# A change to a kernel

A Trainium2 kernel in raw Bass. Each change is traced through the code before it is run; then its result is given, and at the end why.

## The inputs

From the reference program:

~~~python
D_MODEL = 1024
BATCH = 1
SEQ = 256
DEPTH = 2
GRID_W = 64
MEM_LEN = 256
HEAD_DIM = 64
DA_HEADS = 4
DA_VDIM = 2 * HEAD_DIM
DA_QK = DA_HEADS * 2 * HEAD_DIM
DA_V = DA_HEADS * DA_VDIM
Q_BLOCK = 128
NA_HEADS = 8
NA_W = NA_HEADS * HEAD_DIM
NA_WIN_ROWS = 8
NA_WIN_COLS = 16
NA_QCOLS = 16
NA_KCOLS = 32
SC_W = 512
SC_K = 3
N_BRANCH = 3
BRANCH_W = 512
IN_SPLITS = (DA_QK, DA_QK, DA_V, NA_W, NA_W, NA_W, SC_W, SC_W, SC_W, N_BRANCH * D_MODEL)
IN_COLS = 7680
XA_HEADS = 4
XA_DIM = D_MODEL // XA_HEADS
D_FF = 2816
FFN_K = 3
ROPE_THETA = 10000.0
LN_EPS = 1e-5
D_MIX = D_MODEL
GLA_HEADS = 4
GLA_DK = 64
GLA_DV = 128
GLA_QK = GLA_HEADS * GLA_DK
GLA_WIDTH = GLA_HEADS * GLA_DV
GLA_LOWRANK = 16
GLA_TAU = 16.0
GLA_CHUNK = 64
SSD_HEADS = 8
SSD_HEADDIM = 64
SSD_WIDTH = SSD_HEADS * SSD_HEADDIM
SSD_GROUPS = 2
SSD_STATE = 64
SSD_BC = SSD_GROUPS * SSD_STATE
SSD_CONV = 4
SSD_CONV_DIM = SSD_WIDTH + 2 * SSD_BC
SSD_CHUNK = 128
D_FF_2 = 3584
N_EXPERTS = 8
TOP_K = 2
EPS = 1e-6
def setup_inputs(seed=0):
    out = dict(first_inputs(seed))
    for name, value in second_inputs(seed + 1).items():
        if name != "x":
            out[name + "_2"] = value
    return out
def setup_inputs(seed=0):
    import zlib
    import numpy as np
    out = dict(_drawn_inputs(seed))
    spreads = {}
    factors = {'lam_q1': 3.766,
     'lam_q2': 4.191,
     'lam_k2': 5.825,
     'subln_g': 8.0,
     'rpb': 8.0,
     'ffn_conv_b': 7.385,
     'norm1_w_2': 3.745,
     'gla_a_b_2': 5.076,
     'gla_norm_w_2': 8.0,
     'conv_b_2': 6.269,
     'ssd_norm_w_2': 26.762,
     'norm2_w_2': 3.473,
     'final_norm_w_2': 23.072,
     'd_skip_2': 30.057}
    for name, (base, spread) in spreads.items():
        noise = np.random.default_rng([zlib.crc32(name.encode()), seed]).standard_normal(out[name].shape)
        drawn = base * np.exp(spread * noise) if base else spread * noise
        out[name] = __import__('jax').numpy.asarray(drawn.astype(out[name].dtype))
    for name, factor in factors.items():
        out[name] = (out[name] * factor).astype(out[name].dtype)
    return out
~~~

## The kernel

This version passes the check below. Parts that the changes do not touch are left out, as marked.

~~~python
import math
from contextlib import ExitStack, contextmanager
import numpy as np
import concourse.bass as bass
from concourse import mybir
F32 = mybir.dt.float32
F32R = mybir.dt.float32r
ALU = mybir.AluOpType
ACT = mybir.ActivationFunctionType
AX = mybir.AxisListType
P = 128
TOK = 256
D = 1024
KD = D // P
# ... lines 15 to 17 left out
CH = 2048
CW = CH // KD
FF1, FF2 = 2816, 3584
EXPERTS = 8
EC = 512
ETILES = EC // P
WK = CH // EC
STEPS = FF2 // EC
DEPTH_HI = 4
# ... lines 27 to 30 left out
FIRST = {(kind, s): 2 * n for n, (kind, s) in enumerate(EXPERT_PARTS)}
# ... lines 32 to 37 left out
class Follow:
    def __init__(self, eng, own, given=()):
        self.eng, self.own, self.last = eng, own, own
        self.here, self.followed = {s.name: 1 for s in given}, set()
    def now(self, sem):
        return self.here.get(sem.name, 0)
    def bump(self, sem, by=1):
        self.followed.add(sem.name)
        self.here[sem.name] = self.here.get(sem.name, 0) + by
    def next(self, sem, by=1):
        self.bump(sem, by)
        return self.now(sem)
    def count(self, sem):
        self.last = sem if sem is not None else self.own
        self.bump(self.last)
        return self.last
    @contextmanager
    def trip(self, per):
        start = dict(self.here)
        yield
        wrong = {s: self.here.get(s, 0) - start.get(s, 0) for s in set(self.here) | set(per)
                 if s in self.followed and per.get(s, 0) != self.here.get(s, 0) - start.get(s, 0)}
        if wrong:
            BAD.append((per, wrong))
        for s in set(per) - self.followed:
            self.here[s] = start.get(s, 0) + per[s]
# ... lines 64 to 71 left out
LAYER1 = {
# ... lines 73 to 76 left out
    "bank_full3": 15, "bank_full4": 12, "bank_full5": 11, "bank_full6": 14, "bank_full7": 14, "bias_in": 256,
# ... lines 78 to 84 stand in the diff
    "up_full1": 5, "var_ready": 3, "vector_step": 164, "w_loaded0": 240, "w_loaded1": 240, "w_loaded3": 256,
    "w_loaded4": 256, "w_used0": 21, "w_used1": 21, "w_used2": 6, "w_used3": 21, "w_used4": 21, "w_used5": 5,
    "x_hi_ready": 12, "x_lo_ready": 12, "x_pieces": 6, "x_ready": 3,}
LAYER1B = {
# ... lines 89 to 92 left out
    "bank_full3": 15, "bank_full4": 12, "bank_full5": 11, "bank_full6": 14, "bank_full7": 14, "bias_in": 256,
# ... lines 94 to 100 stand in the diff
    "up_full1": 5, "var_ready": 3, "vector_step": 160, "w_loaded0": 240, "w_loaded1": 240, "w_loaded3": 256,
# ... lines 102 to 119 stand in the diff
        io[n] for n in ("w_in", "w_branch", "w_mix_out", "xa_q", "xa_kv", "xa_o", "ffn_w_in", "ffn_w_out"))
    with ExitStack() as ctx:
        def sb(name, *shape, dt=F32):
            return ctx.enter_context(nc.sbuf_tensor(name, [P, *shape], dt))
        def in_scope(scope, name, *shape, dt=F32):
            return scope.enter_context(nc.sbuf_tensor(name, [P, *shape], dt))
        def sem(name):
            return ctx.enter_context(nc.semaphore(name))
        def tiles(ap, k):
            return ap.rearrange("p (k t) -> p k t", k=k)
        def spread(ap, k):
            return ap.rearrange("p (o t) -> p o t", o=1).broadcast_to([P, k, ap.shape[1]])
        with ExitStack() as twin:
            ring_low = in_scope(twin, "ring_low", 6, CH, dt=F32R)
        ring_head = sb("ring_head", 6, CH)
        xT = sb("xT", KD, TOK)
# ... lines 136 to 176 left out
        with ExitStack() as loads:
# ... lines 178 to 189 left out
            with ExitStack() as mixer:
                qa, ka, qb, gb, gc, hc = (in_scope(mixer, n, 4, TOK) for n in ("qa", "ka", "qb", "gb", "gc", "hc"))
                va, vb = (in_scope(mixer, n, 2, 512) for n in ("va", "vb"))
# ... lines 193 to 199 stand in the diff
        xe_hi, xe_lo = (sb(n, KD, P, dt=F32R) for n in ("xe_hi", "xe_lo"))
        eact_hi, eact_lo = (sb(n, ETILES, P, dt=F32R) for n in ("eact_hi", "eact_lo"))
        highs = [chunk_high[:, :], ring_low[:, 5, :], ring_low[:, 2, :]]
# ... lines 203 to 207 left out
        def ring(s):
            return ring_head[:, s, :] if s < 6 else ring_tail[:, s - 6, :]
# ... lines 210 to 213 left out
        eps1, eps2, one = (const[:, c:c + 1] for c in (C_EPS1, C_EPS2, C_ONE))
        banks = ctx.enter_context(nc.psum_tensor("bank", [P, 8, 512], F32))
        bank = [banks[:, b, :] for b in range(8)]
# ... lines 217 to 240 left out
        w_used = [sem(f"w_used{s}") for s in range(6)]
        bank_full = [sem(f"bank_full{b}") for b in range(8)]
        bank_free = [sem(f"bank_free{b}") for b in range(8)]
        tensor_step, vector_step, scalar_step, pool_step = (sem(n + "_step") for n in ("tensor", "vector", "scalar", "pool"))
        inputs_in, mem_in, par_in, bias_in, par2_in = (sem(n) for n in ("inputs_in", "mem_in", "par_in", "bias_in", "par2_in"))
        windows_out, const_in = sem("windows_out"), sem("const_in")
        x_ready, y_ready, mean_ready, centred = sem("x_ready"), sem("y_ready"), sem("mean_ready"), sem("centred")
        x_pieces, y_pieces = sem("x_pieces"), sem("y_pieces")
        squares_ready, var_ready, std_ready = sem("squares_ready"), sem("var_ready"), sem("std_ready")
        summed, added, inv_ready, scaled = (sem(n) for n in ("summed", "added", "inv_ready", "scaled"))
        answer_ready = sem("answer_ready")
        mixer_in, peak_ready, exp_ready, probs_ready = (
            sem("mixer_in"), sem("peak_ready"), sem("exp_ready"), sem("probs_ready"))
        heads_ready, merged_ready, lam_dot, lam_exp = sem("heads_ready"), sem("merged_ready"), sem("lam_dot"), sem("lam_exp")
        sub_squares, sub_std, gates_ready = sem("sub_squares"), sem("sub_std"), sem("gates_ready")
        cond_ready = sem("cond_ready")
        gate_full, up_full, conv_ready, silu_ready, act_ready = (
            [sem(f"{n}{i}") for i in range(2)] for n in ("gate_full", "up_full", "conv_ready", "silu_ready", "act_ready"))
        ada_loaded = [sem(f"ada_loaded{s}") for s in range(SLOTS - 6)]
# ... lines 260 to 266 stand in the diff
            "part_hi", "part_done", "gate_silu", "turn_ready", "turned", "eact_hi_ready", "eact_ready"))
        gather_full, gather_hi, gather_free = sem("gather_full"), sem("gather_hi"), sem("gather_free")
        ffn_summed, out_done = sem("ffn_summed"), sem("out_done")
# ... lines 270 to 291 left out
        def gate_rows(k):
            n, br = (k - 12) // 3, (2, 0, 1)[(k - 12) % 3]
            return 8 * br + 2 * n
        def kpn(w):
            return w.rearrange("(k p) n -> p k n", p=P)
        cuts = [[(c, CW)] for c in (2064, 2320, 2576)] + [[(1536, 16), (2832, 8)]] + [[(c, CW)] for c in (0, 256, 512, 768, 1552, 1808, 1024, 1280)]
# ... lines 298 to 345 stand in the diff
            held = {}
            for dst, src in ((yT, kpn(io["xT"])), (eln[:, :], io["eln"]), (const[:, 0:C_ROT], io["const"][:, 0:C_ROT]),
                             (const[:, C_HALF:C_ALL], io["const"][:, C_HALF:C_ALL])):
                sp.dma_start(dst, src).then_inc(inputs_in, 16)
            def load(pieces, s, loaded=w_loaded, apart=None):
                sp.wait_ge(w_used[s], f.now(w_used[s]))
                f.bump(w_used[s])
                if s in held:
                    sp.wait_ge(chunk_done, held.pop(s))
                pieces = pieces if isinstance(pieces, list) else [pieces]
                k, n = pieces[0].shape[1], sum(piece.shape[2] for piece in pieces) if apart is None else NARROW
                dst = tiles(ring(s)[:, 0:k * n], k)
                at = 0
# ... lines 359 to 371 stand in the diff
                    for k in range(24):
                        parts.append((w_in[l], 6 + k if k < 12 else 18 + gate_rows(k) // 2))
# ... lines 374 to 376 left out
                    for i, (w, c) in enumerate(parts):
                        load(kpn(w)[:, :, c * CW:(c + 1) * CW], SLOT_OF[i % 4])
                        if (l, i) == (0, 1):
                            sp.dma_start(const[:, C_ROT:C_HALF], io["const"][:, C_ROT:C_HALF]).then_inc(const_in, 16)
# ... lines 381 to 387 stand in the diff
                for n in range(4):
                    load(kpn(io["w_out_2"][l])[:, :, n * CW:(n + 1) * CW], mixer_place(l, len(cuts) + n)[1])
                done = mixer_place(l, 0)[0]
                held.update({2: done + (15, 14)[l], 5: done + (14, 15)[l]})
                names = [("ffn_w_gate_2", "ffn_w_up_2", "ffn_w_down_2"), ("moe_w_gate_2", "moe_w_up_2", "moe_w_down_2")][l]
# ... lines 393 to 399 stand in the diff
                        for e in range(EXPERTS):
                            for c, (kind, step, i) in enumerate(PARTS):
                                w = {"gate": wg, "up": wu, "down": wd}[kind]
                                load(tiles(w[e, 2 * step + i], 2 if kind == "down" else WK), c % 6, ffn_loaded)
                    def answer(turns):
                        for q in range(4):
                            sp.wait_ge(answer_ready, 4 * turns + q + 1)
                            sp.dma_start(kpn(io["out"])[:, 2 * q:2 * q + 2, :], yT[:, 2 * q:2 * q + 2, :]).then_inc(out_done, 16)
                    experts()
                    answer(0)
                    sp.wait_ge(crowd_ready, f.next(crowd_ready))
                    with sp.If(sp.value_load(crowded[0:1, 0:1], min_val=0, max_val=1) > 0):
                        experts()
                        answer(1)
                        sp.wait_ge(out_done, 128)
# ... lines 415 to 462 left out
        def _(pe):
            f = Follow(pe, tensor_step, free)
            spent = []
            def mm(out, lhsT, rhs, start, stop, done=None, **kw):
                ins = nc.tensor.matmul(out, lhsT, rhs, start=start, stop=stop, **kw)
                if done is not None:
                    ins.then_inc(f.count(done), 1)
                elif spent:
                    ins.then_inc(f.count(w_used[spent.pop()]), 1)
# ... lines 472 to 483 left out
            def three(b, i, x, k=KD, turned=False, order=None, before=None, mixer=False):
# ... lines 485 to 490 left out
                for n, (p, t, j) in enumerate(order):
# ... lines 492 to 497 left out
                    else:
                        end = n == len(order) - 1
# ... lines 500 to 503 left out
            def three_normed(b, i, mixer=False):
                def before(p, t, j):
                    ready = (x_hi_ready, x_lo_ready, None)[p]
# ... lines 507 to 551 left out
            def turn_probs(u, n):
# ... lines 553 to 557 left out
# ... lines 558 to 610 stand in the diff
                mean_piece(q)
            norm_var()
            for l in range(DEPTH):
                with f.trip(LAYERS[l]):
# ... lines 615 to 747 left out
                    folds = range(12 * l, 12 * l + 12)
# ... lines 749 to 755 stand in the diff
                        mean_piece(q, 3)
                    modulation(2, folds[8:10], 12 * l)
                    norm_var(idle=(0, 8), rest=lambda: modulation(2, folds[10:12], 12 * l, True))
            for l in range(DEPTH):
# ... lines 760 to 891 left out
                def out_part(n, tops):
# ... lines 893 to 898 left out
                    for t in tops:
                        for j in range(2):
                            for p in range(3):
# ... lines 902 to 904 left out
                                else:
                                    end = last and (t, j, p) == (tops[-1], 1, 2)
# ... lines 907 to 920 left out
                if l == 0:
# ... lines 922 to 928 stand in the diff
# ... lines 929 to 963 left out
                    def widen(e, kind, step, b, fresh=False):
                        for i in range(2):
                            hi, lo = part(e, FIRST[kind, step] + i, WK)
# ... lines 967 to 978 left out
                    def down(e, step):
                        pe.wait_ge(eact_ready, f.next(eact_ready))
                        for i in range(2):
                            tops = range(2 * i, 2 * i + 2)
                            hi, lo = part(e, FIRST["down", step] + i, 2)
                            for t in tops:
                                for x, w, last in ((eact_hi, hi, False), (eact_hi, lo, False), (eact_lo, hi, True)):
                                    for n in range(2):
                                        end = (step, t) == (STEPS - 1, ETILES - 1) and last
                                        mm(bank[4 + n][:, :], x[:, t, :], w[:, t - 2 * i, n * 512:(n + 1) * 512],
                                           (step, t) == (0, 0) and w is hi and x is eact_hi, end,
                                           part_done if last and (t, n) == (tops[-1], 1) else None)
# ... lines 991 to 1053 left out
        def _(dve):
# ... lines 1055 to 1076 left out
            def normed(src, gains, biases=None, halves=(x_hi, x_lo), covered=None):
                hi, lo = halves
# ... lines 1079 to 1106 left out
            def peaks(u, scale, add=None):
# ... lines 1108 to 1112 left out
                else:
                    v.scalar_tensor_tensor(s, pairs(b), -scale, add, ALU.mult, ALU.subtract).then_inc(f.count(bank_free[b]), 1)
                dve.wait_ge(f.last, f.now(f.last))
                v.tensor_reduce(peak[:, b, :], s, AX.X, ALU.min).then_inc(f.count(peak_ready), 1)
            def normalise(u, difference):
# ... lines 1118 to 1127 left out
                    v.scalar_tensor_tensor(p[:, 0, :], p[:, 0, :], total[:, b, 0:1], p[:, 1, :], ALU.mult, ALU.add).then_inc(f.count(probs_ready), 1)
# ... lines 1129 to 1148 stand in the diff
            normed(yT, eln[:, 0:8], eln[:, 8:16], xs)
            low_part(0, 1)
            low_part(0, 2)
            for l in range(DEPTH):
                with f.trip(LAYERS[l]):
                    def mix_lambda():
# ... lines 1155 to 1159 left out
                        v.tensor_reduce(lam[:, 0:2], tiles(scores[:, 0, 0:128], 2), AX.X, ALU.add).then_inc(f.count(lam_dot), 1)
                        dve.wait_ge(lam_exp, f.next(lam_exp))
# ... lines 1162 to 1301 left out
                    for h in range(4):
# ... lines 1303 to 1305 left out
                        v.tensor_tensor(xs[1][:, part, :], pairs(b), xs[0][:, part, :].bitcast(F32), ALU.subtract).then_inc(f.count(bank_free[b]), 1)
# ... lines 1307 to 1309 left out
                    for n in range(4):
                        dve.wait_ge(bank_full[n], f.next(bank_full[n]))
                        residual(n, n, bank_free[n])
# ... lines 1313 to 1321 stand in the diff
                        dve.wait_ge(f.last, f.now(f.last))
                        dve.wait_ge(gate_full[p], f.next(gate_full[p]))
                        g, b = pairs(2 * p), 2 * p
                        for j in range(2):
                            v.tensor_scalar(conva[:, p, j, :], g[:, j, :], ffp[:, 4 * j + 1:4 * j + 2], ffp[:, 4 * j + 3:4 * j + 4],
                                            ALU.mult, ALU.add).then_inc(f.count(vector_step), 1)
                        dve.wait_ge(f.last, f.now(f.last))
                        for j in range(2):
                            v.scalar_tensor_tensor(conva[:, p, j, 1:TOK], g[:, j, 0:TOK - 1], ffp[:, 4 * j:4 * j + 1],
                                                   conva[:, p, j, 1:TOK], ALU.mult, ALU.add).then_inc(f.count(vector_step), 1)
                        dve.wait_ge(f.last, f.now(f.last))
# ... lines 1333 to 1339 stand in the diff
# ... lines 1340 to 1342 left out
                    for n in range(4):
                        dve.wait_ge(ffn_summed, f.next(ffn_summed))
# ... lines 1345 to 1369 left out
            for l in range(DEPTH):
# ... lines 1371 to 1527 left out
                def out_low(t):
                    dve.wait_ge(src_hi, 12 * DEPTH + 2 * l + (1 if t else 2))
                    hi, lo = (out_hi, out_lo) if t else (xs[0][:, 0:4, :], xs[1][:, 0:4, :])
                    v.tensor_tensor(lo[:, :, :], merged[:, t:t + 4, :], hi[:, :, :].bitcast(F32), ALU.subtract).then_inc(src_lo, 1)
# ... lines 1532 to 1539 left out
                for n in range(4):
                    dve.wait_ge(bank_full[n], f.next(bank_full[n]))
                    add_gated(l, 0, n, n, added)
# ... lines 1543 to 1553 stand in the diff
                    for t in range(2):
# ... lines 1555 to 1559 left out
                    v.tensor_tensor(pair[:, 0:2], b2[:, :, 1], b2[:, :, 0], ALU.subtract).then_inc(f.count(route_in), 1)
# ... lines 1561 to 1596 left out
                    def form(c):
                        dve.wait_ge(part_done, c)
                        dve.wait_ge(gate_silu, f.next(gate_silu))
                        v.scalar_tensor_tensor(eact, esilu, share, bank[2], ALU.mult, ALU.mult).then_inc(f.count(turn_ready), 1)
                    def finish():
                        dve.wait_ge(eact_hi_ready, f.next(eact_hi_ready))
                        v.tensor_tensor(eact_lo[:, :, :], both, eact_hi[:, :, :].bitcast(F32), ALU.subtract).then_inc(f.count(eact_ready), 1)
# ... lines 1604 to 1671 left out
                if l == 0:
                    mixer_low(1, 0)
                    mixer_low(1, 1)
                    for n in range(4):
                        dve.wait_ge(ffn_summed, f.next(ffn_summed))
# ... lines 1677 to 1679 left out
        def _(eng):
            f = Follow(eng, scalar_step, free)
            a = nc.scalar
# ... lines 1683 to 1691 stand in the diff
                loads[at] += 16
                eng.wait_ge(w_loaded[at], loads[at])
# ... lines 1694 to 1700 stand in the diff
                loads[at] += 32 if i == 3 else 16
                eng.wait_ge(w_loaded[at], loads[at])
# ... lines 1703 to 1711 stand in the diff
                    ins = a.activation(xT[:, k, :], yT[:, k, :], ACT.Identity, bias=biases[:, k:k + 1])
                ins.then_inc(f.count(x_ready), 1)
            def norm(eps, src, before, each=True, at=4, covered=(None, None), more=False, same=False, between=()):
                if not same:
                    a.preload_act_table(ACT.Sqrt)
                for q in range(4):
                    if q == 0 or each:
                        eng.wait_ge(before, f.next(before))
                    a.activation(squares[:, 2 * q:2 * q + 2, :], src[:, 2 * q:2 * q + 2, :], ACT.Square).then_inc(f.count(squares_ready), 1)
                    for at_piece, hide in between:
                        if at_piece == q:
                            hide()
                if covered[0] is not None:
                    covered[0]()
                eng.wait_ge(var_ready, f.next(var_ready))
                a.activation(std[:, :], bank[at][:, 0:TOK], ACT.Sqrt, bias=eps).then_inc(f.count(std_ready), 1)
                if covered[1] is not None:
                    covered[1]()
                if not more:
                    a.preload_act_table(ACT.Silu if eps is eps2 else ACT.Exp)
            def biased(dst, biases, pieces, done):
                for q in range(4):
# ... lines 1734 to 1736 left out
                    ins.then_inc(f.count(done if q == 3 else pieces), 1)
            def scale_part(n):
                w = tiles(ring_tail[:, n % 3, :], KD)
                eng.wait_ge(ada_loaded[n % 3], 16 * (n // 3 + 1))
# ... lines 1741 to 1767 stand in the diff
# ... lines 1768 to 1785 left out
            for l in range(DEPTH):
                with f.trip(LAYERS[l]):
# ... lines 1788 to 1872 left out
                    def out_high(h):
                        b = 2 + h % 2
                        eng.wait_ge(bank_full[b], f.now(bank_full[b]) + LAYERS[l][f"bank_full{b}"] - 2 + h // 2)
                        a.copy(xs[0][:, 2 * h:2 * h + 2, :], tiles(bank[b][:, :], 2)).then_inc(src_hi, 1)
                    out_high(0)
                    out_high(1)
                    take(7, vb[:, :, CW:2 * CW])
                    high_part(l, 60)
# ... lines 1881 to 1895 stand in the diff
# ... lines 1896 to 1898 left out
                    if l + 1 < DEPTH:
                        biased(xs[0], par[:, A_LNB + 16:A_LNB + 24], x_hi_ready, x_hi_ready)
                        kept(par[:, A_LNB + 16:A_LNB + 24])
# ... lines 1902 to 1907 stand in the diff
                if l == 0:
                    norm(eps2, xT, x_ready, False, same=True)
# ... lines 1910 to 1975 left out
                a.activation(std[:, 4:12], bank[4][:, 0:8], ACT.Sqrt, bias=eps2, scale=1.0 * D // P).then_inc(f.count(normed_std), 1)
                eng.wait_ge(normed_sum, f.next(normed_sum))
                a.activation(std[:, 12:14], bank[2][:, 0:2], ACT.Sqrt, bias=eps2, scale=2.0).then_inc(f.count(normed_std), 1)
                a.preload_act_table(ACT.Silu)
                eng.wait_ge(merged_ready, 2 * l + 1)
                a.copy(out_hi[:, :, :], merged[:, 4:8, :]).then_inc(src_hi, 1)
# ... lines 1982 to 1985 left out
# ... lines 1986 to 1995 stand in the diff
                    def high(e, c, done):
                        if done > 0:
                            eng.wait_ge(part_done, done)
                        eng.wait_ge(ffn_loaded[c % 6], f.next(ffn_loaded[c % 6], 16))
                        a.copy(ew_hi[:, (e * len(PARTS) + c) % DEPTH_HI, :], ring(c % 6)).then_inc(f.count(part_hi), 1)
# ... lines 2001 to 2007 left out
                    def form():
                        a.activation(esilu, bank[0], ACT.Silu).then_inc(f.count(gate_silu), 1)
                    def finish():
                        eng.wait_ge(turned, f.next(turned))
                        a.copy(eact_hi[:, :, :], both).then_inc(f.count(eact_hi_ready), 1)
# ... lines 2013 to 2128 left out
        for at, value in ((B_N1, columns(np.asarray(i["norm1_w_2"])[l])), (B_N2, columns(np.asarray(i["norm2_w_2"])[l])),
                          (B_ADA, columns(np.asarray(i["ada_b_2"])[l])), (B_AB, columns(np.asarray(i["gla_a_b_2"])[l])),
                          (B_GN, columns(np.asarray(i["gla_norm_w_2"])[l])), (B_CW, columns(np.asarray(i["conv_w_2"])[l])),
                          (B_CB, columns(np.asarray(i["conv_b_2"])[l])), (B_DTB, rows(np.asarray(i["dt_bias_2"])[l])),
                          (B_ALOG, rows(np.asarray(i["a_log_2"])[l])),
                          (B_DS, columns(np.repeat(np.asarray(i["d_skip_2"])[l], 64))),
# ... lines 2135 to 2152 left out
~~~

## The check

Each version is built for the chip and then run in the instruction-level simulator with its race detector on. The run must end, and the outputs must be finite and agree with the reference within bounds. A version can fail by a data race, a semaphore race, a deadlock, NaN or inf, wrong values, a read of memory that it has not written, or a refusal by the build. The simulator fills memory that was never written with NaN and refuses most reads of bytes that still belong to an earlier tile.

## Change 1, to the kernel above

~~~diff
--- before.py
+++ after.py
@@ -78,7 +78,7 @@
     "centred": 12, "conv_ready0": 6, "conv_ready1": 5, "down_done": 10, "exp_ready": 20, "ffn_loaded0": 96,
     "ffn_loaded1": 96, "ffn_loaded2": 96, "ffn_loaded3": 80, "ffn_loaded4": 80, "ffn_loaded5": 80, "ffn_summed": 4,
     "fold_step": 0, "folded": 12, "gate_full0": 6, "gate_full1": 5, "gates_ready": 12, "heads_ready": 1,
-    "hi_ready0": 17, "hi_ready1": 16, "inv_ready": 3, "lam_dot": 1, "lam_exp": 1, "mean_ready": 3, "mixer_in": 2,
+    "inv_ready": 3, "lam_dot": 1, "lam_exp": 1, "mean_ready": 3, "mixer_in": 2,
     "mod_ready": 24, "mod_scaled": 24, "par_in": 16, "peak_ready": 20, "probs_ready": 20, "product_ready0": 6,
     "product_ready1": 5, "scalar_step": 2, "scaled": 12, "silu_ready0": 6, "silu_ready1": 5,
     "squares_ready": 12, "src_ready": 5, "std_ready": 3, "sub_squares": 1, "sub_std": 1, "summed": 4, "up_full0": 6,
@@ -94,7 +94,7 @@
     "centred": 12, "conv_ready0": 6, "conv_ready1": 5, "down_done": 10, "exp_ready": 20, "ffn_loaded0": 96,
     "ffn_loaded1": 96, "ffn_loaded2": 96, "ffn_loaded3": 80, "ffn_loaded4": 80, "ffn_loaded5": 80, "ffn_summed": 4,
     "fold_step": 0, "folded": 12, "gate_full0": 6, "gate_full1": 5, "gates_ready": 12, "heads_ready": 1,
-    "hi_ready0": 17, "hi_ready1": 16, "inv_ready": 3, "lam_dot": 1, "lam_exp": 1, "mean_ready": 3, "mixer_in": 2,
+    "inv_ready": 3, "lam_dot": 1, "lam_exp": 1, "mean_ready": 3, "mixer_in": 2,
     "mod_ready": 24, "mod_scaled": 24, "par_in": 16, "peak_ready": 20, "probs_ready": 20, "product_ready0": 6,
     "product_ready1": 5, "scalar_step": 2, "scaled": 12, "silu_ready0": 6, "silu_ready1": 5,
     "squares_ready": 12, "src_ready": 5, "std_ready": 3, "sub_squares": 1, "sub_std": 1, "summed": 4, "up_full0": 6,
@@ -102,18 +102,6 @@
     "w_loaded4": 256, "w_used0": 21, "w_used1": 21, "w_used2": 6, "w_used3": 21, "w_used4": 21, "w_used5": 5,
     "x_hi_ready": 8, "x_lo_ready": 8, "x_pieces": 3, "x_ready": 3,}
 LAYERS = (LAYER1, LAYER1B)
-FFN1_TRIP = {
-    "act_hi_ready0": 1, "act_hi_ready1": 1, "act_ready0": 1, "act_ready1": 1, "conv_ready0": 1, "conv_ready1": 1,
-    "down_done": 2, "ffn_loaded0": 16, "ffn_loaded1": 16, "ffn_loaded2": 16, "ffn_loaded3": 16, "ffn_loaded4": 16,
-    "ffn_loaded5": 16, "gate_full0": 1, "gate_full1": 1, "hi_ready0": 3, "hi_ready1": 3, "product_ready0": 1,
-    "product_ready1": 1, "silu_ready0": 1, "silu_ready1": 1, "up_full0": 1, "up_full1": 1, "vector_step": 12,
-    "w_used0": 1, "w_used1": 1, "w_used2": 1, "w_used3": 1, "w_used4": 1, "w_used5": 1,}
-FFN2_TRIP = {
-    "act_hi_ready0": 1, "act_hi_ready1": 1, "act_ready0": 1, "act_ready1": 1, "down_done": 2, "ffn_loaded0": 16,
-    "ffn_loaded1": 16, "ffn_loaded2": 16, "ffn_loaded3": 16, "ffn_loaded4": 16, "ffn_loaded5": 16, "gate_full0": 1,
-    "gate_full1": 1, "hi_ready0": 3, "hi_ready1": 3, "product_ready0": 1, "product_ready1": 1, "silu_ready0": 1,
-    "silu_ready1": 1, "up_full0": 1, "up_full1": 1, "w_used0": 1, "w_used1": 1, "w_used2": 1, "w_used3": 1,
-    "w_used4": 1, "w_used5": 1,}
 BAD = []
 def program(nc, io):
     w_in, w_branch, w_mix, xa_q, xa_kv, xa_o, ffn_in, ffn_out = (
@@ -193,7 +181,7 @@
                 qhalf = [[in_scope(mixer, f"qhalf{a}{m}", 4, TOK) for m in range(2)] for a in range(2)]
                 probsT = in_scope(mixer, "probsT", 2, 2, 2, TOK)
             with ExitStack() as ffns:
-                w_hi, w_lo = (in_scope(ffns, n, 2, CH, dt=F32R) for n in ("w_hi", "w_lo"))
+                w_hi = in_scope(ffns, "w_hi", DEPTH_HI, CH, dt=F32R)
                 x_hi, x_lo = (in_scope(ffns, n, KD, TOK, dt=F32R) for n in ("x_hi", "x_lo"))
                 act_hi, act_lo = (in_scope(ffns, n, 2, 2, TOK, dt=F32R) for n in ("act_hi", "act_lo"))
         ew_hi, ew_lo = (sb(n, DEPTH_HI, CH, dt=F32R) for n in ("ew_hi", "ew_lo"))
@@ -260,7 +248,7 @@
         fold_step = sem("fold_step")
         mod_scaled, folded, mods_full, mods_taken = sem("mod_scaled"), sem("folded"), sem("mods_full"), sem("mods_taken")
         ffn_loaded = [sem(f"ffn_loaded{s}") for s in range(6)]
-        hi_ready = [sem(f"hi_ready{h}") for h in range(2)]
+        ffn_hi, ffn_lo, ffn_done = sem("ffn_hi"), sem("ffn_lo"), sem("ffn_done")
         down_done, x_hi_ready, x_lo_ready = sem("down_done"), sem("x_hi_ready"), sem("x_lo_ready")
         product_ready, act_hi_ready = ([sem(f"{n}{i}") for i in range(2)] for n in ("product_ready", "act_hi_ready"))
         part_hi, part_done, gate_silu, turn_ready, turned, eact_hi_ready, eact_ready = (sem(n) for n in (
@@ -298,48 +286,34 @@
         def due(d, folds):
             span = 28 if folds == 12 else 36
             return d * folds // span if 0 < d <= span else folds if d > span else 0
-        def ffn_steps(up, down, n, engine, per, f):
+        ffn_base = (0, 3 * (FF1 // CW), 6 * (FF1 // CW))
+        def ffn_steps(up, down, n):
             up(0, 0)
-            for i in range((n - 1) // 2):
-                with f.trip(per):
-                    up(1, 2 * i + 1)
-                    down(0, 2 * i)
-                    up(0, 2 * i + 2)
-                    down(1, 2 * i + 1)
-            if n % 2 == 0:
-                up(1, n - 1)
-                down(0, n - 2)
+            for i in range(1, n):
+                up(i % 2, i)
+                down((i - 1) % 2, i - 1)
             down((n - 1) % 2, n - 1)
-        def dense_steps(split_of, form, finish, n, engine, per, f, side):
+        def ffn_slot(i, n):
+            if i == 3 * n - 1:
+                return 3 * ((n - 1) % 2) + 2
+            return (0, 1)[i] if i < 2 else (3, 4, 2, 0, 1, 5)[(i - 2) % 6]
+        def ffn_low(i, n):
+            return w_hi[:, (i + 1) % DEPTH_HI, :] if i == 3 * n - 1 else ring_low[:, ffn_slot(i, n), :]
+        def dense_steps(split_of, form, finish, n, side):
             calls = [0]
-            def split(s, h, last):
-                split_of(s, h, last)
-                calls[0] += 1
-                side(calls[0])
-            for i in range((n - 1) // 2):
-                with f.trip(per):
-                    form(0, 2 * i)
-                    split(3, 0, 1 if i else 0)
-                    finish(0)
-                    split(4, 1, 5 if i else 1)
-                    split(2, 0, 3)
-                    form(1, 2 * i + 1)
-                    split(0, 1, 4)
-                    finish(1)
-                    split(1, 0, 2)
-                    split(5, 1, 0)
-            form(0, n - 2 + n % 2)
-            if n % 2 == 0:
-                split(3, 0, 1)
-                finish(0)
-                split(4, 1, 5)
-                split(2, 0, 3)
-                form(1, n - 1)
-                finish(1)
-                split(5, 1, 4)
-            else:
-                finish(0)
-                split(2, 0, 1)
+            def split():
+                if calls[0] < 3 * n - 2:
+                    split_of(calls[0] + 2)
+                    calls[0] += 1
+                    side(calls[0])
+            for i in range(n):
+                form(i % 2, i)
+                if i < n - 1:
+                    split()
+                finish(i % 2, i)
+                if i < n - 1:
+                    split()
+                split()
         @block.sync
         def _(sp):
             f = Follow(sp, tensor_step, free)
@@ -359,13 +333,13 @@
                 for piece in pieces:
                     sp.dma_start(dst[:, :, at:at + piece.shape[2]], piece).then_inc(loaded[s], 16)
                     at += piece.shape[2] if apart is None else apart
-            def ffn(gate, up_w, down_w, n, per):
+            def ffn(gate, up_w, down_w, n):
                 def up(p, i):
                     load(up_w(i), 3 * p + 1, ffn_loaded)
                     load(gate(i), 3 * p, ffn_loaded)
                 def down(p, i):
                     load(down_w(i), 3 * p + 2, ffn_loaded)
-                ffn_steps(up, down, n, sp, per, f)
+                ffn_steps(up, down, n)
             for l in range(DEPTH):
                 with f.trip(LAYERS[l]):
                     parts = [(w_in[l], c) for c in range(6)]
@@ -381,7 +355,7 @@
                     held.update({2: CHUNKS * l + 60, 5: CHUNKS * l + 62})
                     ffn(lambda i: kpn(ffn_in[l])[:, :, bass.ds(i * CW + FF1, CW)],
                         lambda i: kpn(ffn_in[l])[:, :, bass.ds(i * CW, CW)],
-                        lambda i: kpn(ffn_out[l, bass.ds(i * CW, CW), :]), FF1 // CW, FFN1_TRIP)
+                        lambda i: kpn(ffn_out[l, bass.ds(i * CW, CW), :]), FF1 // CW)
             for l in range(DEPTH):
                 for i, cut in enumerate(cuts):
                     load([kpn(io["w_in_2"][l])[:, :, c:c + n] for c, n in cut], mixer_place(l, i)[1], apart=DT_AT if i == 3 else None)
@@ -393,7 +367,7 @@
                 wg, wu, wd = (io[n] for n in names)
                 if l == 0:
                     ffn(lambda i: kpn(wg[0])[:, :, bass.ds(i * CW, CW)], lambda i: kpn(wu[0])[:, :, bass.ds(i * CW, CW)],
-                        lambda i: kpn(wd[0, bass.ds(i * CW, CW), :]), FF2 // CW, FFN2_TRIP)
+                        lambda i: kpn(wd[0, bass.ds(i * CW, CW), :]), FF2 // CW)
                 else:
                     sp.dma_start(router_w[:, :, :], kpn(io["router_w_2"][0])).then_inc(router_in, 16)
                     def experts():
@@ -558,53 +532,66 @@
                 ins.then_inc(f.count(bank_full[b]), 1)
             def probs_turned(u):
                 pe.wait_ge(bank_free[4 + u % 2], f.now(bank_free[4 + u % 2]))
-            def ffn(n, per, cover=None):
-                seq = [0]
-                def halves(s, k, n):
-                    h = seq[0] % 2
-                    seq[0] += 1
-                    pe.wait_ge(w_used[s], f.next(w_used[s]))
-                    return [tiles(t[:, h, 0:k * n], k) for t in (w_hi, w_lo)]
+            def ffn(which, n, cover=None):
+                at = [0]
+                def halves(k):
+                    i = at[0]
+                    at[0] += 1
+                    pe.wait_ge(ffn_lo, ffn_base[which] + (2 if (which, i) == (2, 0) else i + 1))
+                    return i, tiles(w_hi[:, i % DEPTH_HI, :], k), tiles(ffn_low(i, n), k)
+                def released(out, lhsT, rhs, **kw):
+                    nc.tensor.matmul(out, lhsT, rhs, start=False, stop=False, skip_group_check=True).then_inc(ffn_done, 1)
                 def first():
-                    hi, lo = halves(0, KD, CW)
-                    for w, x, ready in ((hi, x_hi, x_hi_ready), (lo, x_hi, None), (hi, x_lo, x_lo_ready)):
-                        for t in range(KD):
+                    i, hi, lo = halves(KD)
+                    for w, x, ts, ready in ((hi, x_hi, range(KD), x_hi_ready), (lo, x_hi, range(KD - 1), None),
+                                            (hi, x_lo, range(KD), x_lo_ready), (lo, x_hi, (KD - 1,), None)):
+                        for t in ts:
                             if ready is not None and t % 2 == 0:
                                 pe.wait_ge(ready, pieces_of(ready))
                             for j in range(2):
-                                end = x is x_lo and t == KD - 1
-                                mm(bank[0][:, j * TOK:(j + 1) * TOK], w[:, t, j * P:(j + 1) * P], x[:, t, :],
-                                   (w is hi, x is x_hi, t, j) == (True, True, 0, 0), end, gate_full[0] if end and j else None,
-                                   skip_group_check=True)
-                def up(p, i):
+                                out, lhsT = bank[0][:, j * TOK:(j + 1) * TOK], w[:, t, j * P:(j + 1) * P]
+                                if x is x_lo and (t, j) == (KD - 1, 1):
+                                    released(out, lhsT, x[:, t, :])
+                                else:
+                                    end = w is lo and t == KD - 1
+                                    mm(out, lhsT, x[:, t, :], (w is hi, x is x_hi, t, j) == (True, True, 0, 0), end,
+                                       gate_full[0] if end and j else None, skip_group_check=True)
+                    spent.append(ffn_slot(i, n))
+                def up(p, step):
                     for o, full in ((0, gate_full[p]), (1, up_full[p])):
-                        if (i, o) == (0, 0):
+                        if (step, o) == (0, 0):
                             first()
                             continue
-                        hi, lo = halves(3 * p + o, KD, CW)
+                        i, hi, lo = halves(KD)
                         for j in range(2):
                             for t in range(KD):
                                 cols, out = slice(j * P, (j + 1) * P), bank[2 * p + o][:, j * TOK:(j + 1) * TOK]
+                                last = (j, t) == (1, KD - 1)
                                 mm(out, hi[:, t, cols], x_hi[:, t, :], t == 0, False)
-                                mm(out, hi[:, t, cols], x_lo[:, t, :], False, False)
-                                mm(out, lo[:, t, cols], x_hi[:, t, :], False, t == KD - 1, full if (j, t) == (1, KD - 1) else None)
-                def down(p, i):
-                    last = i == n - 1
-                    if last and cover is not None:
+                                (released if last else mm)(out, hi[:, t, cols], x_lo[:, t, :], start=False, stop=False)
+                                mm(out, lo[:, t, cols], x_hi[:, t, :], False, t == KD - 1, full if last else None)
+                        spent.append(ffn_slot(i, n))
+                def down(p, step):
+                    final = step == n - 1
+                    if final and cover is not None:
                         cover()
-                    hi, lo = halves(3 * p + 2, 2, D)
+                    i, hi, lo = halves(2)
                     pe.wait_ge(act_ready[p], f.next(act_ready[p]))
-                    for t, m in [(t, m) for m in range(KD) for t in range(2)] if last else [(t, m) for t in range(2) for m in range(KD)]:
+                    for t, m in [(t, m) for m in range(KD) for t in range(2)] if final else [(t, m) for t in range(2) for m in range(KD)]:
                         cols, out = slice(m * P, (m + 1) * P), bank[4 + m // 2][:, (m % 2) * TOK:(m % 2 + 1) * TOK]
-                        mm(out, hi[:, t, cols], act_hi[:, p, t, :], (i, t, m % 2) == (0, 0, 0), False, skip_group_check=True)
-                        mm(out, hi[:, t, cols], act_lo[:, p, t, :], False, False, skip_group_check=True)
+                        last = (t, m) == (1, KD - 1)
+                        mm(out, hi[:, t, cols], act_hi[:, p, t, :], (step, t, m % 2) == (0, 0, 0), False, skip_group_check=True)
                         if last:
+                            released(out, hi[:, t, cols], act_lo[:, p, t, :])
+                        else:
+                            mm(out, hi[:, t, cols], act_lo[:, p, t, :], False, False, skip_group_check=True)
+                        if final:
                             mm(out, lo[:, t, cols], act_hi[:, p, t, :], False, (t, m % 2) == (1, 1),
                                ffn_summed if (t, m % 2) == (1, 1) else None, skip_group_check=True)
                         else:
-                            mm(out, lo[:, t, cols], act_hi[:, p, t, :], False, False,
-                               down_done if (t, m) == (1, KD - 1) else None, skip_group_check=True)
-                ffn_steps(up, down, n, pe, per, f)
+                            mm(out, lo[:, t, cols], act_hi[:, p, t, :], False, False, down_done if last else None, skip_group_check=True)
+                    spent.append(ffn_slot(i, n))
+                ffn_steps(up, down, n)
             pe.wait_ge(inputs_in, f.next(inputs_in, 64))
             pe.wait_ge(pool_step, f.next(pool_step))
             for q in range(4):
@@ -749,7 +736,7 @@
                     def first_columns():
                         pe.wait_ge(folded, 12 * (l + 1))
                         modulation(2, folds[0:5], 12 * l)
-                    ffn(FF1 // CW, FFN1_TRIP, first_columns)
+                    ffn(l, FF1 // CW, first_columns)
                     modulation(2, folds[5:8], 12 * l)
                     for q in range(4):
                         pe.wait_ge(summed, f.next(summed))
@@ -922,7 +909,7 @@
                     def first_columns():
                         pe.wait_ge(folded, 48)
                         modulation(1, range(24, 29), 24)
-                    ffn(FF2 // CW, FFN2_TRIP, first_columns)
+                    ffn(2, FF2 // CW, first_columns)
                 else:
                     pe.wait_ge(router_in, 16)
                     w = router_w
@@ -1129,20 +1116,22 @@
                 else:
                     r = total[:, b, :].rearrange("p (m o) -> p m o", o=1).broadcast_to([P, 2, TOK])
                     v.tensor_tensor(p, p, r, ALU.mult).then_inc(f.count(probs_ready), 1)
-            def split_low(s, h, last=None):
-                dve.wait_ge(hi_ready[h], f.next(hi_ready[h]))
-                v.tensor_tensor(w_lo[:, h, :], ring(s), w_hi[:, h, :].bitcast(F32), ALU.subtract).then_inc(w_used[s], 1)
-            def dense(form, n, per, first, folds):
+            def split_low(which, i, n, order=None):
+                dve.wait_ge(ffn_hi, ffn_base[which] + (i if order is None else order) + 1)
+                if i == 3 * n - 1:
+                    dve.wait_ge(ffn_done, ffn_base[which] + i + 2 - DEPTH_HI)
+                v.tensor_tensor(ffn_low(i, n), ring(ffn_slot(i, n)), w_hi[:, i % DEPTH_HI, :].bitcast(F32), ALU.subtract).then_inc(ffn_lo, 1)
+            def dense(which, form, n, first, folds):
                 def side(d):
                     for k in range(due(d - 2, folds), due(d - 1, folds)):
                         fold_down(first + k)
-                def finish(p):
+                def finish(p, i):
                     dve.wait_ge(up_full[p], f.next(up_full[p]))
                     dve.wait_ge(silu_ready[p], f.next(silu_ready[p]))
                     v.tensor_tensor(act[:, p, :, :], silu[:, p, :, :], pairs(2 * p + 1), ALU.mult).then_inc(f.count(product_ready[p]), 1)
                     dve.wait_ge(act_hi_ready[p], f.next(act_hi_ready[p]))
                     v.tensor_tensor(act_lo[:, p, :, :], act[:, p, :, :], act_hi[:, p, :, :].bitcast(F32), ALU.subtract).then_inc(f.count(act_ready[p]), 1)
-                dense_steps(split_low, form, finish, n, dve, per, f, side)
+                dense_steps(lambda i: split_low(which, i, n), form, finish, n, side)
             dve.wait_ge(inputs_in, f.next(inputs_in, 64))
             norm_centre()
             low_part(0, 0)
@@ -1313,9 +1302,9 @@
                         if n == 0:
                             low_part(l, 61)
                         if n == 2:
-                            split_low(0, 0)
+                            split_low(l, 0, FF1 // CW)
                     norm_centre()
-                    split_low(1, 1)
+                    split_low(l, 1, FF1 // CW)
                     normed(yT, par[:, A_LNG + 8:A_LNG + 16], par[:, A_LNB + 8:A_LNB + 16])
                     def form(p, i):
                         v.tensor_copy(ffp[:, :], par[:, bass.ds(i * 8 + A_FF, 8)]).then_inc(f.count(vector_step), 1)
@@ -1333,7 +1322,7 @@
                         for j in range(2):
                             v.scalar_tensor_tensor(conva[:, p, j, 0:TOK - 1], g[:, j, 1:TOK], ffp[:, 4 * j + 2:4 * j + 3],
                                                    conva[:, p, j, 0:TOK - 1], ALU.mult, ALU.add).then_inc(f.count(conv_ready[p] if j else vector_step), 1)
-                    dense(form, FF1 // CW, FFN1_TRIP, 12 * l, 12)
+                    dense(l, form, FF1 // CW, 12 * l, 12)
                     dve.wait_ge(x_ready, f.now(x_ready) + 3)
                     for i in range(2):
                         if l + 1 < DEPTH:
@@ -1543,11 +1532,11 @@
                     if n == 0:
                         mixer_low(l, 15)
                     if l == 0 and n in (1, 2):
-                        split_low(2 - n, 2 - n)
+                        split_low(2, 2 - n, FF2 // CW, n - 1)
                 rms_gain(l, 1)
                 normed(xT, gain, mods[:, l, 24:32] if l == 0 else None)
                 if l == 0:
-                    dense(lambda p, i: f.bump(gate_full[p]), FF2 // CW, FFN2_TRIP, 24, 24)
+                    dense(2, lambda p, i: f.bump(gate_full[p]), FF2 // CW, 24, 24)
                 else:
                     take(0, tiles(logit, 2), tiles(bank[0][:, 0:16], 2))
                     dve.wait_ge(f.last, f.now(f.last))
@@ -1683,9 +1672,12 @@
             def take(b, dst, src=None):
                 eng.wait_ge(bank_full[b], f.next(bank_full[b]))
                 a.copy(dst, tiles(bank[b][:, :], 2) if src is None else src).then_inc(f.count(bank_free[b]), 1)
-            def split_high(s, h):
+            def split_high(which, i, n):
+                s = ffn_slot(i, n)
                 eng.wait_ge(ffn_loaded[s], f.next(ffn_loaded[s], 16))
-                a.copy(w_hi[:, h, :], ring(s)).then_inc(f.count(hi_ready[h]), 1)
+                if i >= DEPTH_HI:
+                    eng.wait_ge(ffn_done, ffn_base[which] + i + 1 - DEPTH_HI)
+                a.copy(w_hi[:, i % DEPTH_HI, :], ring(s)).then_inc(ffn_hi, 1)
             loads = [0] * 6
             def high_part(l, i):
                 n, at = (4 if 30 <= i < 42 else 8) * CW, SLOT_OF[i % 4]
@@ -1694,7 +1686,7 @@
                 if i >= 3:
                     eng.wait_ge(chunk_done, CHUNKS * l + i - 2)
                 elif l:
-                    eng.wait_ge(*((folded, 12 * l), (down_done, 10 * l), (ffn_summed, 4 * l - 3))[i])
+                    eng.wait_ge(*((folded, 12 * l), (down_done, 10 * l + 1), (ffn_summed, 4 * l - 3))[i])
                 a.copy(highs[i % 3][:, 0:n], ring(at)[:, 0:n]).then_inc(chunk_hi, 1)
             def mixer_high(l, i):
                 count, at, high, n = mixer_place(l, i)
@@ -1703,9 +1695,9 @@
                 if i >= 3:
                     eng.wait_ge(chunk_done, count - 2)
                 elif l:
-                    eng.wait_ge(*((folded, 48), (down_done, 33), (ffn_summed, 9))[i])
+                    eng.wait_ge(*((folded, 48), (down_done, 34), (ffn_summed, 9))[i])
                 else:
-                    eng.wait_ge(*((folded, 24), (down_done, 20), (ffn_summed, 5))[i])
+                    eng.wait_ge(*((folded, 24), (down_done, 21), (ffn_summed, 5))[i])
                 a.copy(high[:, 0:n], ring(at)[:, 0:n]).then_inc(chunk_hi, 1)
             def kept(biases):
                 for k in range(KD):
@@ -1741,27 +1733,19 @@
                 for k in range(KD):
                     ins = a.activation(w[:, k, :], w[:, k, :], ACT.Copy, scale=cond[:, k:k + 1])
                 ins.then_inc(mod_scaled, 1)
-            def dense(silu_of, n, per, first, folds):
+            def dense(which, silu_of, n, first, folds):
                 def side(d):
                     for k in range(due(d - 1, folds), due(d, folds)):
                         scale_part(first + k)
-                f.bump(gate_full[0])
-                done = {0: gate_full[0], 1: up_full[0], 2: down_done, 3: gate_full[1], 4: up_full[1]}
-                def split(s, h, last):
-                    if last == 5:
-                        eng.wait_ge(down_done, f.now(down_done))
-                    elif (s, last) == (3, 0):
-                        eng.wait_ge(gate_full[0], f.now(gate_full[0]))
-                    else:
-                        eng.wait_ge(done[last], f.next(done[last]))
-                    if s == 5:
-                        f.bump(down_done)
-                    split_high(s, h)
-                def finish(p):
+                downs = f.now(down_done)
+                def finish(p, i):
                     silu_of(p)
                     eng.wait_ge(product_ready[p], f.next(product_ready[p]))
+                    if i >= 2:
+                        eng.wait_ge(down_done, downs + i - 1)
                     a.copy(act_hi[:, p, :, :], act[:, p, :, :]).then_inc(f.count(act_hi_ready[p]), 1)
-                dense_steps(split, lambda p, i: None, finish, n, eng, per, f, side)
+                dense_steps(lambda i: split_high(which, i, n), lambda p, i: None, finish, n, side)
+                f.bump(down_done, n - 1)
             def exps(u):
                 b = u % 2
                 eng.wait_ge(peak_ready, f.next(peak_ready))
@@ -1881,15 +1865,15 @@
                     out_high(2)
                     out_high(3)
                     high_part(l, 61)
-                    split_high(0, 0)
-                    split_high(1, 1)
+                    split_high(l, 0, FF1 // CW)
+                    split_high(l, 1, FF1 // CW)
                     norm(eps1, yT, centred)
                     biased(x_hi, par[:, A_LNB + 8:A_LNB + 16], x_hi_ready, x_hi_ready)
                     kept(par[:, A_LNB + 8:A_LNB + 16])
                     def silu_conv(p):
                         eng.wait_ge(conv_ready[p], f.next(conv_ready[p]))
                         a.activation(silu[:, p, :, :], conva[:, p, :, :], ACT.Silu).then_inc(f.count(silu_ready[p]), 1)
-                    dense(silu_conv, FF1 // CW, FFN1_TRIP, 12 * l, 12)
+                    dense(l, silu_conv, FF1 // CW, 12 * l, 12)
                     for i in range(3):
                         if l + 1 < DEPTH:
                             high_part(l + 1, i)
@@ -1902,6 +1886,7 @@
                     else:
                         biased(xT, par[:, A_LNB + 16:A_LNB + 24], x_pieces, x_ready)
             def silu_gate(p):
+                eng.wait_ge(gate_full[p], f.next(gate_full[p]))
                 a.activation(silu[:, p, :, :], tiles(bank[2 * p][:, :], 2), ACT.Silu).then_inc(f.count(silu_ready[p]), 1)
             f.bump(x_ready, -1)
             for l in range(DEPTH):
@@ -1986,10 +1971,10 @@
                 eng.wait_ge(merged_ready, 2 * l + 2)
                 a.copy(xs[0][:, 0:4, :], merged[:, 0:4, :]).then_inc(src_hi, 1)
                 mixer_high(l, 15)
-                norm(eps2, xT, added, between=((0, lambda: split_high(1, 1)), (2, lambda: split_high(0, 0))) if l == 0 else ())
+                norm(eps2, xT, added, between=((0, lambda: split_high(2, 1, FF2 // CW)), (2, lambda: split_high(2, 0, FF2 // CW))) if l == 0 else ())
                 if l == 0:
                     biased(x_hi, mods[:, l, 24:32], x_hi_ready, x_hi_ready)
-                    dense(silu_gate, FF2 // CW, FFN2_TRIP, 24, 24)
+                    dense(2, silu_gate, FF2 // CW, 24, 24)
                     for i in range(3):
                         mixer_high(1, i)
                 else:
~~~

### Trace

1. Hunks in order.
 - LAYERS: `hi_ready0/1` removed. FFN1_TRIP and FFN2_TRIP removed.
 - SBUF: `w_hi` goes to 4 slots and `w_lo` is gone.
 - Semaphores: `hi_ready` x2 replaced by `ffn_hi`, `ffn_lo`, `ffn_done`.
 - `ffn_steps`/`dense_steps` unrolled without trips; new `ffn_slot`, `ffn_low`, `ffn_base`.
 - SP: `ffn` loses `per`.
 - PE: waits `ffn_lo`, increments `ffn_done`, and releases `w_used` through `spent`.
 - DVE: `split_low` writes `ring_low`, or `w_hi` for the last part.
 - ACT: `split_high` gated by `ffn_done`; `down_done` thresholds raised by 1; `finish` waits on `down_done`; `silu_gate` waits on `gate_full`.

2. Space. Before: 2 tensors x 2 x 2048 x 4 = 32768 bytes. After: 4 x 8192 = 32768. Growth is zero. There is one semaphore more in total.

3. Slots against the load order. SP loads 1,0,4,3,2,1,0,5,4,3,2... `ffn_slot` gives parts 0,1 -> 0,1; 2,3,4 -> 3,4,2; 5,6,7 -> 0,1,5. With n=11, part 31 has 29%6=5 -> slot 5 (step 9), and part 32 -> slot 2. With n=14, part 40 -> slot 2 and part 41 -> slot 5. All agree with `3 * p + ...`.

4. Low in place. `ring_low` is allocated in `twin`, which closes before `ring_head` is allocated, so slot s of both has the same bytes. `split_low` reads `ring(s)` and writes the identical range element for element. It waits on `ffn_hi`, so ACT's copy of that slot is complete. `tensor_tensor` has no 2-port mode, so exact overlap is harmless. SP may refill only on `w_used[s]`, which PE now increments.

5. Is `w_used` released too early or too late? `spent.append` follows the last low matmul of a part, and the next undone `mm` carries the increment. The Trainium skill's TensorE page says matmuls complete in program order, so all reads are over. Part 6 (slot 1) needs part 1's release, at the first matmul of part 2, whose slot 3 was loaded before. Part 9 (slot 4) needs part 3's, given at part 4 (slot 2, loaded). Part 13 (slot 5) needs part 7's, given at part 8. No cycle. The last part's release (slot 2, n=11) must fall inside the trip, where `w_used2` is 6. The bodies of `modulation` and `mean_piece` are left out, but several follow inside the trip.

6. High slots. Part i waits `ffn_done >= base + i - 3`, so parts 0..i-4 are past `released`. In `up`, `released` is the last `hi` read, at (1,7). In `down` both orders end at (1,7). In `first`, the lone remaining matmul pair reads `lo` t=7. That makes one increment per part: 33, 33, 42, against bases 0, 33, 66. The swallowed `start`/`stop` keywords match the fixed False values.

7. Last low: part 32 goes to `w_hi[:, 1]`, held by part 29. DVE waits `base + 30`, i.e. parts 0..29 released. Part 41 goes to slot 2, held by part 38, and the wait is base+39. Both are exact.

8. Order counters. For which 0 and 1, ACT and DVE go 0,1,2... For which 2, ACT splits 1 then 0. DVE has n=1 -> part 1, order 0, and n=2 -> part 0, order 1. PE waits 66+2 for part 0 and 66+2 for part 1. Each of the three semaphores has one incrementing engine, so no foreign increment can satisfy a wait.

9. Run `dense_steps`. Step k does split 3k+2, finish k, split 3k+3, 3k+4; total 3(n-1)+1 = 3n-2. ACT at k=5: part 17 waits part 13 (down(3)), whose `act_ready` came from finish 3. Part 18 waits part 14 = gate(5), which needs lows up to 14, made at step 4. Part 19 waits up(5). `finish(5)` waits `downs+4`, i.e. down(3), before overwriting `act_hi[1]`; PE does that down before up(5). Last trip, n=11: finish 10 waits down(8), then part 32 waits part 28. Neither waits on something behind itself. DVE's `form(k)` needs gate(k), whose low was made in step k-1.

10. PSUM reuse with the old waits gone. up(k) rewrites banks 2p, 2p+1. PE waits for low 3k-1, which DVE issues in step k-1, after `finish(k-2)` waited `act_hi_ready`. The latter depends on `product_ready`, so DVE's read is complete, and `silu_ready` covers ACT's read. Down's banks 4-7 are never reset inside one FFN.

11. Follow counters. ACT no longer follows `gate_full` in the layers, so `trip` adds 6 and 5 each: 12 and 10 after two layers. `silu_gate` then waits 13, the right next value. `down_done` is bumped by n-1 = 10 per layer, matching LAYERS.

12. First use of `w_hi[2]` and `w_hi[3]`, which may cover mixer buffers. ACT writes them in dense, after `norm` waited `centred` and `var_ready`, later than DVE's former writes of `w_lo` in about the same bytes. Nothing printed uses those mixer buffers that late.

13. Raised thresholds: could 10*l+1, 21 and 34 be unreachable? PE increments `down_done` 10, 10 and 13 times: 33. Waiting 34 needs a start value of 1. `Follow` sets `given` semaphores to 1, and the `free` list is in lines left out. If `down_done` is not in it, ACT waits for an eleventh down that lies behind its own high chunk: a hang. If it is, old 10*l meant only nine downs, enough then because DVE's read of `ring(5)` was ordered by `product_ready`. In-place lows make the tenth down necessary, since `highs[1]` overwrites slot 5 while part 31's low is read there. All three constants move by exactly this one. Starting from 0, the old values would already be exact and the edit pointless. The printed lines do not settle it, but the start value 1 fits both versions.

14. `highs[2]` (slot 2) is gated by the first `ffn_summed`, before final down finishes. Its low is in `w_hi`, and its ring bytes were read before PE began. After the second FFN the highs swap slots 2 and 5, as the `held` offsets for `l` = 1 show, so 34 guards slot 2 (part 40, the 13th down) and `ffn_summed` 9 guards slot 5. Consistent.

15. Weighing. No printed line shows a race or a cycle. The riskiest access is ACT's write of the next layer's high over slot 5's in-place low, closed by `(down_done, 10 * l + 1)`. The same line is the one possible hang, depending on an unseen initial value that the consistency of the edit favours. The forecast is a pass.

Verdict before the run: it passes the check (chance of passing: 77 in 100).

### Result

The version read memory that it had not written, or went out of bounds.

~~~text
RuntimeError: Attempt to read data for sbuf tensor ring_head (id: 7) accessed memory that's potentially conflicting with
  - ring_low (line 113, 
~~~

## Trying a fix

The cut message reports a `ring_head` read reaching bytes still owned by `ring_low`; line 113 of the failing version is the `return` of `in_scope`. Cut 3 loads 16 columns at 0 and 8 at `DT_AT`, while its layout is `NARROW` wide. The columns between are not loaded, yet `mixer_high` likely copies them with the rest. Before the change they held an older `ring_head` load, finite and harmless. Chunk 3 is likely its slot's first use after an FFN, and `split_low` now writes `ffn_low` there through `ring_low`, so the gap keeps that owner. The other printed cuts are contiguous. The load can fill the gap. Shortening the high copy would leave the low subtraction reading it. Widening only the first DMA keeps `mixer_high`'s increment of 32.

~~~diff
--- before.py
+++ after.py
@@ -359,5 +359,6 @@
             for l in range(DEPTH):
                 for i, cut in enumerate(cuts):
-                    load([kpn(io["w_in_2"][l])[:, :, c:c + n] for c, n in cut], mixer_place(l, i)[1], apart=DT_AT if i == 3 else None)
+                    load([kpn(io["w_in_2"][l])[:, :, c:c + (DT_AT if (i, c) == (3, 1536) else n)] for c, n in cut],
+                         mixer_place(l, i)[1], apart=DT_AT if i == 3 else None)
                 for n in range(4):
                     load(kpn(io["w_out_2"][l])[:, :, n * CW:(n + 1) * CW], mixer_place(l, len(cuts) + n)[1])
~~~

The first DMA now covers columns 0 to `DT_AT` and the second starts exactly there, so they do not overlap and still give 32. The extra columns are finite weights in place of stale ones, whose products were already unused. No memory or semaphore is added. The patch rests on `NARROW` being likely `DT_AT + 8`; a longer tail would repeat the message. A later fault, such as the raised `down_done` thresholds, could also still be hidden. Chance of passing: 77 in 100.

The patched version passed the check.

The run confirms that filling the columns before `DT_AT` ends the refused read, and the outputs still agree with the reference; the patched version was not run on a chip. The patch cures the fault by loading real weights and adds no wait. It only widens the first DMA. The reader of the gap, the use of its products and `NARROW` as `DT_AT + 8` were guesses at left-out lines. No second spaced load is printed.

## Why change 1 failed

By the check's rule, shared bytes belong to the tensor through which they were last written, so a refill restores `ring_head` as owner only of the bytes that it writes. Before the change FFN lows went to the separate `w_lo`, and the columns that cut 3 skips kept the finite words of an older `ring_head` load. After the change the lows are written through `ring_low` into the ring's own slots, so the columns that cut 3 skips still belong to `ring_low` when they are read through `ring_head`. A chip would read finite leftovers there too, so likely only the checker objects.

The trace in hindsight. Step 4 established that `ring_head` and `ring_low` share bytes and then tested only `split_low`'s own in-place read. It stopped at "SP may refill only on `w_used[s]`", which orders a refill but does not show that it rewrites every byte later read. Step 14 likewise looked at mixer highs for order, not coverage. No step visited `cuts` or the piece loop of `load`. Step 15 called ACT's write over slot 5's in-place low the riskiest access; the refused access was a read through `ring_head`.

The printed code raised the question: widths 16 and 8, a layout `NARROW` wide, and `at += piece.shape[2] if apart is None else apart`. A separate `apart` argument is pointless unless the pieces leave a gap.

Step 13's possible hang does not occur in the simulator: the patched version keeps `(down_done, 10 * l + 1)`, 21 and 34, and its run ends.

To carry over. When a change starts writing a ring's bytes through a second, overlapping tensor, list every later load into those slots and check that every byte its readers take has been written again through the tensor that they read. Look first at narrow or spaced loads, whose gaps keep the previous writer's bytes.
